# A change to a kernel

A Trainium2 kernel in raw Bass. Each change is traced through the code before it is run; then its result is given, and at the end why.

## The inputs

From the reference program:

~~~python
D_MODEL = 1024
BATCH = 1
SEQ = 512
DEPTH = 2
N_BRANCHES = 4
BRANCH_WIDTH = D_MODEL // 2
D_FF = 2816
ROPE_THETA = 10000.0
NORM_EPS = 1e-6
M2_HEAD_DIM = 64
M2_HEADS = BRANCH_WIDTH // M2_HEAD_DIM
M2_GROUPS = 2
M2_STATE = 64
M2_CONV = 4
M2_CHUNK = 128
M2_CONV_DIM = BRANCH_WIDTH + 2 * M2_GROUPS * M2_STATE
M2_IN = BRANCH_WIDTH + M2_CONV_DIM + M2_HEADS
S5_GROUP = 16
S5_GROUPS = BRANCH_WIDTH // S5_GROUP
S5_STATE = 64
S5_IN = BRANCH_WIDTH
DSA_HEAD_DIM = 64
DSA_HEADS = BRANCH_WIDTH // DSA_HEAD_DIM
DSA_IDX_HEADS = 4
DSA_IDX_DIM = 64
DSA_TOPK = 256
DSA_QBLOCK = 128
DSA_IN = 3 * BRANCH_WIDTH + DSA_IDX_HEADS * DSA_IDX_DIM + DSA_IDX_DIM + DSA_IDX_HEADS
HG_HEADS = 4
HG_KDIM = 128
HG_VDIM = BRANCH_WIDTH // HG_HEADS
HG_CHUNK = 32
HG_IN = 2 * HG_HEADS * HG_KDIM + 2 * BRANCH_WIDTH
D_IN = M2_IN + S5_IN + DSA_IN + HG_IN
IN_SPLITS = [M2_IN, M2_IN + S5_IN, M2_IN + S5_IN + DSA_IN]
kernel_name = "hybrid_gated_ssd_s5_dsa_hgrn2_macaron"
~~~

The reference program's inputs, by name, type and shape:

~~~text
x: float32 [1, 512, 1024]
positions: int32 [1, 512]
ffn1_norm: float32 [2, 1024]
ffn1_w1: float32 [2, 1024, 2816]
ffn1_w3: float32 [2, 1024, 2816]
ffn1_w2: float32 [2, 2816, 1024]
mix_norm: float32 [2, 1024]
w_in: float32 [2, 1024, 5708]
w_gate: float32 [2, 1024, 4096]
w_branch: float32 [2, 4, 512, 1024]
w_out: float32 [2, 1024, 1024]
m2_conv_w: float32 [2, 4, 768]
m2_conv_b: float32 [2, 768]
m2_dt_bias: float32 [2, 8]
m2_a_log: float32 [2, 8]
m2_d: float32 [2, 8]
m2_norm: float32 [2, 512]
s5_lam_re: float32 [2, 32, 64]
s5_lam_im: float32 [2, 32, 64]
s5_b_re: float32 [2, 32, 64, 16]
s5_b_im: float32 [2, 32, 64, 16]
s5_c_re: float32 [2, 32, 16, 64]
s5_c_im: float32 [2, 32, 16, 64]
s5_d: float32 [2, 512]
s5_log_dt: float32 [2, 32]
s5_w_glu: float32 [2, 512, 1024]
dsa_q_norm: float32 [2, 64]
dsa_k_norm: float32 [2, 64]
hg_gamma: float32 [2, 512]
hg_norm: float32 [2, 512]
ffn2_norm: float32 [2, 1024]
ffn2_w1: float32 [2, 1024, 2816]
ffn2_w3: float32 [2, 1024, 2816]
ffn2_w2: float32 [2, 2816, 1024]
~~~

## The kernel

This version passes the check below. Parts that the changes do not touch are left out, as marked.

~~~python
import math
import numpy as np
import concourse.bass as bass
from concourse import mybir
from contextlib import ExitStack
DEPTH, SEQ, DM, DFF = 2, 512, 1024, 2816
BW = DM // 2
P = 128
KT = DM // P
NB = SEQ // P
BT = BW // P
EPS = 1e-6
# ... lines 13 to 27 left out
TURN = {g: i for i, g in enumerate(ORDER)}
# ... lines 29 to 31 left out
LOTS_BY_PAIR = (1, 1, 1, 1) + (1, 1, 1, 1) + (2, 1, 1, 1) + (1, 1, 2, 1)
CONVS_BY_PAIR = {10: (0,), 11: (1,), 12: (2, 3), 13: (4,), 14: (5,)}
PICKS_BY_PAIR = (2, 2, 2, 2, 2, 2, 2, 2, 1, 1, 0, 0, 0, 0, 0, 0)
def script():
    def lots(*kinds):
        return [("lot", k, i) for k, n in kinds for i in range(n)]
    def take(fill, n):
        out = []
        while fill and (n > 0 or fill[0][0] == "merge"):
            n -= fill[0][0] != "merge"
            out.append(fill.pop(0))
        return out
    def weave(steps, fill):
        out, total, used = [], sum(step[0] != "merge" for step in fill), 0
        for i, step in enumerate(steps):
            upto = (i + 1) * total // len(steps)
            out += [step] + take(fill, upto - used)
            used = upto
        return out
    def merges(g, a=0, b=KT // 2):
        return [step for pair in range(a, b)
                for step in (("gate", g, 2 * pair), ("gate", g, 2 * pair + 1), ("branch", g, pair), ("merge", g, pair))]
    def topk(b, first, to):
# ... lines 55 to 63 stand in the diff
    fill = merges(1) + lots(("xbc", 6), ("z", 4))
    s += take(fill, 2) + [("att_start",), ("m2_dt",)] + topk(1, 4, 6) + take(fill, 2)
    picks = topk(1, 6, 8) + topk(2, 0, 8) + topk(3, 0, 8)
    late = []
    for u in range(PAIRS):
        some, picks = picks[:PICKS_BY_PAIR[u]], picks[PICKS_BY_PAIR[u]:]
        s += [("att", u)] + late + some + [("m2_conv", i) for i in CONVS_BY_PAIR.get(u, ())]
        step = take(fill, LOTS_BY_PAIR[u])
        late = [x for x in step if x[0] == "merge"]
        s += [x for x in step if x[0] != "merge"]
# ... lines 74 to 80 left out
    s += [("lot", "hf", 2), ("m2_square",), ("lot", "hf", 3), ("hg_init",), ("hg_gates", 0, 0), ("lot", "hq", 0), ("m2_norm",), ("lot", "hq", 1)]
    s += [("hg_gates", 0, 1), ("m2_end",), ("lot", "hq", 2), ("lot", "hq", 3), ("hg_start",), ("hg_gates", 0, 2)]
    fill = [("lot", "hg", 0), ("pair", "hv", 2)] + [("lot", "hg", i) for i in (1, 2, 3)] + merges(0)
# ... lines 84 to 94 left out
def mix_lots():
    lots = []
    for step in SCRIPT:
        if step[0] == "lot":
            lots.append(step[1:])
        elif step[0] == "pair":
            lots += [(step[1], step[2]), (step[1], step[2] + 1)]
        elif step[0] == "quad":
            lots += [(step[1], i) for i in range(4)]
        elif step[0] in ("glu", "out"):
            lots.append(step)
        elif step[0] in ("gate", "branch"):
            lots.append((step[0] + str(step[1]), step[2]))
# ... lines 108 to 112 left out
def outputs_of(kind):
    return 2 if kind == "glu" or kind.startswith("branch") else 1
# ... lines 115 to 119 left out
for _i, (_kind, _j) in enumerate(MIX):
# ... lines 121 to 132 left out
CON_SIZES = dict(ident=128, upper=512, blk=128, hgmask=128, hgreset=512, tvec=64, cnz=64, eye16=16,
# ... lines 134 to 141 left out
TILE = SEQ * 4
X_AT, H_AT, RING_AT = 0, 8, 24
MERGED_AT, YHL_AT, ARENA_AT = 48, 56, 64
CON_OFF = 97 * TILE + 96
def trunk(nc, x_in, positions, w_lots, par_in, s5_in, con_in, gamma_in, out, s5_taps, s5_ud, s5_wd):
    f32, f32r, i32, u32 = mybir.dt.float32, mybir.dt.float32r, mybir.dt.int32, mybir.dt.uint32
    ALU, ACT, AX = mybir.AluOpType, mybir.ActivationFunctionType, mybir.AxisListType
    MUL, ADD, SUB = ALU.mult, ALU.add, ALU.subtract
    AFT = ACT
    ctx = ExitStack()
    with ctx:
        def at(name, shape, dt, tile, byte=0):
            return nc.alloc_sbuf_tensor_at(name, shape, dt, offset=BASE + tile * TILE + byte)
# ... lines 155 to 172 left out
        roundc = at("roundc", [P, 1], f32, 0, tail + 704 + 2 * TILE)
# ... lines 174 to 177 left out
        rope_sin = at("rope_sin", [P, SEQ], f32, 0, tail + 96 + TILE)
        def C(name, a=0, b=None):
            k = CON_AT[name]
            return con[:, k + a:k + (CON_SIZES[name] if b is None else b)]
# ... lines 182 to 186 left out
        ident, ones = C("ident"), C("upper", P, 2 * P)
        small = at("small", [P, NB, 12], f32, 0, tail + 96 + 2 * TILE)
        small_t = at("small_t", [P, SEQ], f32, ARENA_AT + 31)
        m2_dt = at("m2_dt", [P, 3, NB, 8], f32, 0, tail + 288 + 2 * TILE)
        m2_ea = at("m2_ea", [P, 8], f32, 0, tail + 672 + 2 * TILE)
        A, M, Y = ARENA_AT, MERGED_AT, YHL_AT
        g_hi = at("g_hi", [P, 8, SEQ], f32r, M)
        g_lo = at("g_lo", [P, 8, SEQ], f32r, Y)
# ... lines 195 to 206 left out
        extra = -(-(tail + 704 + 2 * TILE + 32) // 32) * 32
        ones_r = at("ones_r", [P, P], f32r, 0, extra + 8 * TILE)
        s5_ca = at("s5_ca", [P, 2, 16, S5_Q + 1, 16], f32, A + 4)
        s5_pre = at("s5_pre", [P, 2, 4, 16, 32], f32, A + 13)
        s5_z = [at("s5_z%d" % i, [P, 2, 8, 32, 2], f32, t) for i, t in enumerate((M + 6, Y + 6, A + 13, A + 15))]
# ... lines 212 to 217 left out
        s5_bc = at("s5_bc", [P, 4, 16, 16], f32, 0, extra)
        s5_bp = at("s5_bp", [P, 2, 16, 32], f32, 0, extra + 2 * TILE)
        s5_bbp = at("s5_bbp", [P, 2, 16, 32], f32, 0, extra + 4 * TILE)
        s5_bb = at("s5_bb", [P, 2, 16, 16], f32, 0, extra + 6 * TILE)
        s5_tap = at("s5_tap", [P, 4, 2 * P], f32, 0, extra)
        s5_s = at("s5_s", [P, 2, S5_TILES, S5_CH + 1], f32, 0, extra)
        s5_uc = at("s5_uc", [P, 4, S5_Q, S5_CH], f32, A)
        s5_u = at("s5_u", [P, 32, S5_CH], f32, A + 27)
        s5_w = [[at("s5_w_re0", [P, 8, 64, 2], f32, M + 6), at("s5_w_re1", [P, 8, 64, 2], f32, 0, extra + 6 * TILE)],
                [at("s5_w_im%d" % e, [P, 8, 64, 2], f32, A + 17 + 2 * e) for e in range(2)]]
        s5_pr = at("s5_pr", [P, 4, 2 * SEQ], f32, M)
        s5_t = at("s5_t", [P, 32, P], f32, Y)
# ... lines 230 to 234 left out
        glu_y = [at("glu_y%d" % i, [P, SEQ], f32, A + t) for i, t in enumerate((3, 12))]
        da_mb = at("da_mb", [P, 1280], f32, A)
        da_st = at("da_st", [P, 32, 4], f32, A + 2, TILE // 2)
        da_m8 = at("da_m8", [P, 8], f32, A + 2, TILE // 2 + 512)
        da_p = at("da_p", [P, 4, SEQ], f32, A + 4)
        da_pt = at("da_pt", [P, 2, SEQ], f32, A + 8)
        da_qk = at("da_qk", [P, 8, SEQ], f32, A + 13)
        da_v = at("da_v", [P, NB, BW], f32, A + 21)
        da_qi = at("da_qi", [P, 2, SEQ], f32, A + 25)
        da_ki = at("da_ki", [P, SEQ], f32, 0, extra + 5 * TILE)
        da_s = at("da_s", [P, 4, SEQ], f32, A + 4)
# ... lines 246 to 252 stand in the diff
        m2_xdt = at("m2_xdt", [P, NB, BW], f32, A)
        m2_e = [at("m2_e%d" % i, [P, 1280], f32, A + (4, 4, 13, 13)[i], 5120 * (i % 2)) for i in range(4)]
        m2_dp = at("m2_dp", [P, NB, 64], f32, A + 3)
        acs_t = at("acs_t", [P, SEQ], f32r, A + 9)
        acs_r = at("acs_r", [P, SEQ], f32r, A + 23)
        acs_p = at("acs_p", [P, SEQ], f32, A + 24)
        acs_sel = at("acs_sel", [P, 8], f32r, 0, extra + 7 * TILE)
        m2_rs = at("m2_rs", [P, SEQ], f32, A + 9)
        m2_xc = [at("m2_xc%d" % i, [P, SEQ], f32, 0, extra + (4 + i) * TILE) for i in range(3)] \
            + [at("m2_xc%d" % (3 + i), [P, SEQ], f32, A + t) for i, t in enumerate((25, 26, 12))]
        m2_z = at("m2_z", [P, 4, SEQ], f32, 0, extra)
# ... lines 264 to 266 left out
        m2_t = [at("m2_t%d" % i, [P, SEQ], f32, A + t) for i, t in enumerate((31, 32, 23, 24))]
# ... lines 268 to 272 left out
        hlb = at("hlb", [P, 2, 4], f32, 0, extra + 7 * TILE + 32)
        hdec = at("hdec", [P, 2, NCH], f32, 0, extra + 7 * TILE + 64)
        hst = at("hst", [P, 2, 2, NB], f32, 0, extra + 7 * TILE + 192)
# ... lines 276 to 284 left out
        banks = nc.alloc_psum_tensor("bank", [P, 8, SEQ], f32)
        bank = [banks[:, i] for i in range(8)]
        STREAM = """raw_in0 raw_in1 raw_in2 raw_in3 hi_done lo_done out_done free0 free1 free2 free3 par_in sq_done
            sq_used sum_hi_done sum_lo_done sq_sums rstd_ready h_hi_done h_done silu_done gated_done g_hi_done g_done""".split()
        MIXED = """normed_ready h_step mg_hi_done mg_done s5_in s5_step s5_args s5_powers s5_phase s5_rot
            s5_aj s5_ca_ready s5_mag_ready s5_gen s5_tap_psum s5_tap_done s5_tap_d s5_tap_out s5_w_turned s5_w_out s5_w_in
            s5_u_out s5_u_in s5_bu s5_bu_used s5_state s5_taps_in s5_y s5_y2_act s5_y2_dve s5_back s5_y_used m2_zs
            gel_hi_done gel_done glu_y_done y_hi_done y_done small_psum small_done merge_used da_sq da_low da_ms
            da_ln da_rms da_shifted da_rope da_rot_done da_rel da_relu da_score da_logit da_max da_exp da_rec da_prob
# ... lines 294 to 299 left out
        S = {}
# ... lines 301 to 330 left out
        def split_hi(act, n0, it=0, taken=False):
# ... lines 332 to 337 left out
            act.activation(w_hi[:, s], raw[:, s], AFT.Copy).then_inc(S["hi_done"], 1)
        def split_lo(eng, n0, it=0):
# ... lines 340 to 343 left out
            eng.tensor_tensor(w_lo[:, s], raw[:, s], w_hi[:, s].bitcast(f32), SUB).then_inc(S["lo_done"], 1)
# ... lines 345 to 370 left out
        def _(pe):
# ... lines 372 to 422 left out
            def ffn(which, nb):
                n, g0 = nb, G(which)
                for th, J in enumerate(THIRDS):
# ... lines 426 to 535 left out
            def lot(kind, i):
                n = LOT_AT[(kind, i)]
                gemm_h(n, ready=("h_done", H(2 * KT)) if n == MIX0 + 4 else None)
            def out(i):
# ... lines 540 to 542 left out
                elif i > 1:
# ... lines 544 to 548 left out
            def glu(i):
                n = LOT_AT[("glu", i)]
# ... lines 551 to 553 left out
            def turn_small():
                wait_taken(pe, out_at("ks", 0))
                for b in range(NB):
                    m = pe.transpose(bank[7][:, 16 * b:16 * b + 12], small_t[64:76, P * b:P * (b + 1)],
                                     C("ident")[64:76, 64:76])
                m.then_inc(S["small_psum"], 1)
            def gate(g, i):
                gemm_h(LOT_AT[("gate%d" % g, i)])
            def branch(g, pair):
                n, ready = LOT_AT[("branch%d" % g, pair)], None
# ... lines 564 to 579 left out
            def s5_out(phase):
# ... lines 581 to 600 left out
            def s5_back():
                for f in range(2):
# ... lines 603 to 609 left out
                    m.then_inc(S["s5_back"], 1)
            def s5_end():
                pass
            def merge(g, pair):
                pass
            def glu_mul(i):
# ... lines 616 to 621 stand in the diff
                pass
            def da_rope(g, a, b):
                pass
            def da_norm(g):
                if g == 0:
                    pe.wait_ge(S["da_relu"], 12)
                else:
                    pe.wait_ge(S["da_ln"], 4)
                for j in range(4):
                    pe.wait_ge(S["da_low"], 4 * g + j + 1)
                    pe.matmul(bank[4 + j][:, :], blk_r[:, :], da_hi[g][j][:, :], start=True, stop=False)
                    pe.matmul(bank[4 + j][:, :], blk_r[:, :], da_lo[g][:, j], start=False, stop=True).then_inc(S["da_ms"], 1)
            def da_index(b):
                if b == 1:
                    pe.wait_ge(S["s5_y_used"], 4)
                    wait_taken(pe, out_at("ks", 0))
                    wait_taken(pe, out_at("qi", 1))
                else:
                    pe.wait_ge(S["da_relu"], 4 * (b - 1))
                for hh in range(4):
                    r = slice(64 * (hh % 2), 64 * (hh % 2) + 64)
# ... lines 643 to 656 left out
            def turn(u, e):
# ... lines 658 to 664 left out
                elif v:
# ... lines 666 to 706 left out
            def m2_acs(phase):
# ... lines 708 to 712 left out
                else:
                    pe.wait_ge(S["m2_acs_sum"], 1)
                    pe.wait_ge(S["m2_acs_hi"], 2)
                    for b in range(NB):
                        m = pe.transpose(bank[5][:, 8 * b:8 * b + 8], acs_p[0:8, P * b:P * (b + 1)],
                                         C("ident")[0:8, 0:8])
                    m.then_inc(S["m2_acs_turn"], 1)
            def m2_prep(phase):
# ... lines 721 to 733 left out
                for j in ((0,), (1,), (2, 3))[phase - 3]:
                    at_ = P * 2 if j == 3 else 0
                    for g in range(2):
# ... lines 737 to 739 left out
                        elif j < 3:
# ... lines 741 to 743 left out
            def decays(h):
# ... lines 745 to 747 left out
                elif h == 1:
# ... lines 749 to 756 left out
            def m2_pair(p):
# ... lines 758 to 760 left out
                elif p >= 2:
# ... lines 762 to 824 left out
                m.then_inc(S["hg_op"], 1)
            def hg_norm(h):
                pe.wait_ge(S["hg_o"], NB * (h + 1))
                for j in range(NB):
                    m = pe.transpose(bank[7][:, P * j:P * (j + 1)], he[:, h % 2, 1, P * j:P * (j + 1)], ident)
                m.then_inc(S["hg_turn"], 1)
# ... lines 831 to 837 stand in the diff
                         m2_dt=m2_dt_, m2_silu=m2_silu, m2_acs=m2_acs, m2_lead=m2_lead, m2_pair=m2_pair,
                         m2_norm=m2_norm, m2_end=m2_end, hg_start=hg_start, hg_gates=hg_gates, hg_head=hg_head,
                         hg_norm=hg_norm, hg_end=hg_end, hg_scale=hg_scale, hg_init=hg_init,
                         m2_square=m2_square)
            def mixing():
                for step in SCRIPT:
                    STEPS[step[0]](*step[1:])
# ... lines 845 to 853 left out
        def _(sp):
            upper, freq = CON_AT["blk"], CON_AT["invfreq"]
# ... lines 856 to 877 left out
            for layer in range(DEPTH):
# ... lines 879 to 963 left out
                sp.wait_ge(S["da_rope"], 4)
# ... lines 965 to 987 left out
        def _(pool):
# ... lines 989 to 998 left out
            def s5_matrices():
# ... lines 1000 to 1002 left out
                pool.tensor_tensor(s5_mag[:, :, :], s5_k[:, 12].unsqueeze(2).broadcast_to(wide),
                                   C("cnz").unsqueeze(1).broadcast_to(wide), MUL).then_inc(S["s5_mag_ready"], 1)
                for out, b, w in ((s5_bbp, s5_bp, 32), (s5_bb, s5_bc, 16)):
                    qre, qim = (s5_k[:, i].unsqueeze(2).broadcast_to([P, 16, w]) for i in (19, 20))
                    s5_products(out[:, 0], b[:, 0], qre, b[:, 1], qim, SUB)
                    s5_products(out[:, 1], b[:, 1], qre, b[:, 0], qim, ADD)
                for t in range(4):
# ... lines 1010 to 1014 left out
                    s5_products(s5_ca[:, 1, r], cre, an, cim, ar, SUB)
                pool.sem_inc(S["s5_ca_ready"], 1)
                for b in range(4):
# ... lines 1018 to 1023 left out
                    s5_products(pre[1], bim, ar, bre, an, SUB)
                pool.memset(s5_tap[:, :, 0:P], 0.0).then_inc(S["s5_gen"], 1)
            def mixing():
                pool.wait_ge(S["lo_done"], LOT(MIX0 + 4))
                for step in SCRIPT:
                    if step[0] == "lot":
                        after(*step[1:])
                    elif step[0] == "pair":
                        after(step[1], step[2])
                        after(step[1], step[2] + 1)
                    elif step[0] == "quad":
                        pool.wait_ge(S["lo_done"], LOT(LOT_AT[step[1:]] + 5))
                        for i in range(1, 4):
# ... lines 1037 to 1043 stand in the diff
                            pool.tensor_tensor(da_lo[g][:, j], da_t[g][:, j], da_hi[g][j][:, :].bitcast(f32), SUB) \
                                .then_inc(S["da_low"], 1)
                    elif step[0] in ("gate", "branch"):
                        after(step[0] + str(step[1]), step[2])
            for layer in range(DEPTH):
                OUT.layer = layer
                s5_matrices()
                mixing()
                if layer < DEPTH - 1:
                    pool.wait_ge(S["g_done"], G(1) + 1)
# ... lines 1054 to 1056 left out
        def _(act):
# ... lines 1058 to 1060 left out
            def tile_of(r, i, t):
# ... lines 1062 to 1064 left out
                act.activation(h_hi[:, i], x[:, i], AFT.Copy, scale=PC(GAIN[r], i)).then_inc(S["h_hi_done"], 1)
# ... lines 1066 to 1072 left out
            def rstd_of(r):
                if R(r):
                    act.wait_ge(S["sq_used"], KT * (R(r) + 1))
                    act.activation(sum_hi[:, :], sq_sum[:, :], AFT.Copy).then_inc(S["sum_hi_done"], 1)
# ... lines 1077 to 1080 left out
            def ffn(which, nb):
# ... lines 1082 to 1088 left out
                for th, J in enumerate(THIRDS):
                    def up(it, ahead=False):
                        for q in range(2):
# ... lines 1092 to 1100 left out
                            act.activation(g_hi[:, it * 2 + q], gated[:, q], AFT.Copy).then_inc(S["g_hi_done"], 1)
# ... lines 1102 to 1126 left out
            def trig():
                act.wait_ge(S["p_ang"], 2)
                act.activation(rope_sin[:, :], ang[:, 0], AFT.Sin, scale=C("sign", 0, 1)).then_inc(S["p_trig"], 1)
# ... lines 1130 to 1133 left out
            def s5_prepare(phase):
# ... lines 1135 to 1138 left out
                elif phase == 1:
# ... lines 1140 to 1145 left out
                elif phase == 2:
# ... lines 1147 to 1151 left out
                elif phase == 4:
                    act.wait_ge(S["s5_tap_psum"], 1)
                    act.wait_ge(S["s5_gen"], 1)
                    act.activation(s5_tap[:, :, P:2 * P], bank[4][:, :].rearrange("p (a b) -> p a b", b=P), AFT.Copy) \
                       .then_inc(S["s5_tap_done"], 1)
            def evac(dst, n, func=AFT.Copy, **kw):
# ... lines 1158 to 1162 left out
            def split_y(g, i, src, scale=1.0):
                if TURN[g]:
                    wait_out(act, out_at("branch%d" % ORDER[TURN[g] - 1], KT // 2 - 1, 1))
                act.activation(y_hi[:, i], src, AFT.Copy, scale=scale).then_inc(S["y_hi_done"], 1)
            def pair(kind, i):
                n, dst = LOT_AT[(kind, i)], da_v if kind == "v" else hv
                for half in range(2):
# ... lines 1170 to 1172 left out
                    act.activation(dst[:, 2 * half:2 * half + 2, P * i:P * (i + 2)], src, AFT.Copy) \
# ... lines 1174 to 1176 left out
            def lot(kind, i):
                n = LOT_AT[(kind, i)]
                if kind == "ks":
# ... lines 1180 to 1182 left out
                    act.activation(small_t[64:76, :], src[64:76, :], AFT.Copy)
                    act.activation(da_ki[0:64, :], src[0:64, :], AFT.Copy)
                    act.activation(da_ki[64:128, :], src[0:64, :], AFT.Copy).then_inc(S["free%d" % (t % 4)], 1)
                    split_hi(act, n + 4)
                elif kind in ("q", "k"):
# ... lines 1188 to 1190 left out
                elif kind == "qi":
                    evac(da_qi[:, i], n)
                elif kind == "xbc":
# ... lines 1194 to 1196 left out
                elif kind == "z":
                    evac(m2_z[:, i], n)
                elif kind == "hf":
# ... lines 1200 to 1202 left out
                elif kind == "hq":
# ... lines 1204 to 1206 left out
                elif kind == "hg":
# ... lines 1208 to 1211 left out
            def out_start(phase):
                for i in (range(KT - 2), range(KT - 2, KT))[phase]:
                    act.wait_ge(S["merge_used"], KT * (len(ORDER) - 1) + i + 1)
                    act.activation(mg_hi[:, i], merged[:, i], AFT.Copy).then_inc(S["mg_hi_done"], 1)
            def turn_small():
                act.wait_ge(S["small_psum"], 1)
                src = bank[7][:, 0:64].rearrange("p (b m) -> p b m", m=16)[:, :, 0:12]
                act.activation(small[:, :, :], src, AFT.Copy).then_inc(S["small_done"], 1)
            def gate(g, i):
                n = LOT_AT[("gate%d" % g, i)]
# ... lines 1222 to 1229 left out
            def branch(g, pair):
                split_hi(act, LOT_AT[("branch%d" % g, pair)] + 4)
            def merge(g, pair):
                pass
            def quad(kind, i):
                n = LOT_AT[(kind, i)]
                rstd_of(1)
                for k in range(KT):
# ... lines 1238 to 1244 left out
                    act.activation(h_hi[:, k], normed[:, k % 2], AFT.Copy).then_inc(S["h_hi_done"], 1)
# ... lines 1246 to 1249 left out
            def s5_out(phase):
                if phase:
                    for f in range(2):
                        act.wait_ge(S["s5_y"], f + 1)
                        act.activation(y_columns(f, 0), y_bank(f, 0), AFT.Copy).then_inc(S["s5_y2_act"], 1)
            def s5_back():
                pass
            def s5_end():
                for i in range(4):
                    f, a = i % 2, i // 2
                    act.wait_ge(S["s5_back"], f + 1)
# ... lines 1261 to 1266 left out
                    act.activation(gel_hi[:, i], gel[:, i % 2], AFT.Copy).then_inc(S["gel_hi_done"], 1)
            def glu(i):
                n = LOT_AT[("glu", i)]
                t = OUT[n] + 1
                wait_out(act, t)
                if i >= 2:
                    act.wait_ge(S["glu_y_done"], i - 1)
                act.activation(glu_th[:, i % 2], bank[t % 4][:, :], AFT.Tanh, scale=0.5).then_inc(S["free%d" % (t % 4)], 1)
                split_hi(act, n + 4)
            def glu_mul(i):
                pass
# ... lines 1278 to 1286 stand in the diff
            def da_square(g):
                if g:
                    act.wait_ge(S["gel_done"], 4)
                wait_taken(act, out_at("qk"[g], 3))
                for j in range(4):
                    act.activation(da_t[g][:, j], da_qk[:, 4 * g + j], AFT.Square).then_inc(S["da_sq"], 1)
            def da_rope(g, a, b):
                pass
            def da_norm(g):
                for j in range(4):
                    act.wait_ge(S["da_ms"], 4 * g + j + 1)
                    act.activation(da_t[g][:, j], bank[4 + j][:, :], AFT.Ln, scale=1.0 / 64, bias=epsc[:, :]) \
                       .then_inc(S["da_ln"], 1)
                for j in range(4):
                    act.wait_ge(S["da_ln"], 4 * g + j + 1)
                    act.activation(da_t[g][:, j], da_t[g][:, j], AFT.Exp, scale=-0.5).then_inc(S["da_rms"], 1)
            def da_index(b):
# ... lines 1304 to 1318 left out
            def scale(u):
                hp, b = UNITS[u]
                w = P * (b + 1)
                for v in (2 * u, 2 * u + 1):
                    act.wait_ge(S["da_rec"], v + 1)
                    act.activation(da_p[:, v % 4, 0:w], da_p[:, v % 4, 0:w], AFT.Copy, scale=da_st[:, v, 3:4]) \
                       .then_inc(S["da_prob"], 1)
            def copy(u, e):
# ... lines 1327 to 1331 left out
                act.activation(da_pt[:, e, 0:w], turn_bank(u, e)[:, 0:w], AFT.Copy).then_inc(S["da_pt_ready"], 1)
            def high_att(b, src=bank[7][:, :].rearrange("p (h t) -> p h t", t=P)):
                wait_out(act, out_at("branch%d" % ORDER[TURN[2] - 1], KT // 2 - 1, 1))
                act.activation(y_hi[:, :, P * b:P * (b + 1)], src, AFT.Copy).then_inc(S["y_hi_done"], 1)
# ... lines 1336 to 1339 left out
            def att(u):
# ... lines 1341 to 1345 left out
                if hp == 0 and b:
                    act.wait_ge(S["da_pv"], u)
                    if b == 1:
                        act.wait_ge(S["da_rot_done"], 8)
                        act.activation(da_o[:, :, :].rearrange("p h t -> p (h t)"), bank[7][:, :], AFT.Copy) \
                           .then_inc(S["da_o_done"], 1)
                    elif b == 2:
# ... lines 1353 to 1377 left out
            def m2_acs(phase):
                if phase == 0:
                    act.wait_ge(S["m2_acs_sum"], 1)
                    act.activation(acs_t[32:64, :], acs_p[32:64, :], AFT.Copy).then_inc(S["m2_acs_hi"], 1)
                    act.activation(acs_r[0:32, :], acs_p[0:32, :], AFT.Copy).then_inc(S["m2_acs_hi"], 1)
# ... lines 1383 to 1394 left out
            def m2_square():
# ... lines 1396 to 1399 left out
                act.activation(m2_sh[:, :], m2_t[0][:, :], AFT.Copy).then_inc(S["m2_sq"], 1)
# ... lines 1401 to 1416 left out
            def hg_gates(h, phase):
# ... lines 1418 to 1424 left out
                elif phase == 1:
# ... lines 1426 to 1434 left out
            def hg_head(h, phase):
                if phase == 0:
                    act.wait_ge(S["hg_ket"], h + 1)
                    act.activation(hken[:, :, :].rearrange("p a b -> p (a b)"), bank[5][:, :], AFT.Copy) \
                       .then_inc(S["hg_ken"], 1)
                elif phase == 2:
# ... lines 1441 to 1444 left out
                    act.wait_ge(S["hg_sq"], NB * (h + 1))
                    chain(act.activation(hst[:, h % 2, 1], hst[:, h % 2, 0], AFT.Ln, bias=epsc[:, :]))
                    act.activation(hst[:, h % 2, 1], hst[:, h % 2, 1], AFT.Exp, scale=-0.5).then_inc(S["hg_rms"], 1)
            def hg_norm(h):
                pass
            def hg_end(h):
# ... lines 1451 to 1457 stand in the diff
                         m2_dt=m2_dt_, m2_silu=m2_silu, m2_acs=m2_acs, m2_lead=m2_lead, m2_pair=m2_pair,
                         m2_norm=m2_norm, m2_end=m2_end, hg_start=hg_start, hg_gates=hg_gates, hg_head=hg_head,
                         hg_norm=hg_norm, hg_end=hg_end, hg_scale=hg_scale, hg_init=hg_init,
                         m2_square=m2_square)
            def mixing():
                for step, then in zip(SCRIPT, SCRIPT[1:] + [(None,)]):
# ... lines 1464 to 1466 left out
                    STEPS[step[0]](*step[1:])
            for layer in range(DEPTH):
# ... lines 1469 to 1471 left out
                else:
                    act.wait_ge(S["p_seq"], 2)
                    act.activation(warm, epsc, AFT.Copy)
                    act.wait_ge(S["par_in"], 16)
                    for k in range(KT):
                        act.wait_ge(S["c_x%d" % k], 16 if k == 0 or k % 2 else 32)
                        act.activation(h_hi[:, k], x[:, k], AFT.Copy, scale=PC(GAIN[0], k)).then_inc(S["h_hi_done"], 1)
                        if k == 0:
                            act.wait_ge(S["c_w0"], 16)
                        elif k % 2:
                            act.wait_ge(S["raw_in%d" % (k // 2)], 16)
                        act.activation(w_hi_k[:, k], raw_k[:, k], AFT.Copy).then_inc(S["hi_done" if k % 2 else "p_hi"], 1)
# ... lines 1484 to 1491 left out
        def _(dve):
# ... lines 1493 to 1506 left out
            def low_sum(r):
                V.wait_ge(S["sum_hi_done"], R(r))
                V.tensor_tensor(sum_lo[:, :], sq_sum[:, :], sum_hi[:, :].bitcast(f32), SUB).then_inc(S["sum_lo_done"], 1)
            def low(r, i):
                V.wait_ge(S["h_hi_done"], H(H_RAW[r] + i + 1))
                V.scalar_tensor_tensor(h_lo[:, i], x[:, i], PC(GAIN[r], i), h_hi[:, i].bitcast(f32), MUL, SUB) \
# ... lines 1513 to 1516 left out
            def normalise_h():
                low_sum(1)
                V.wait_ge(S["rstd_ready"], R(2))
                def rest(i):
                    V.wait_ge(S["h_hi_done"], H(2 * KT + i + 1))
                    V.tensor_tensor(h_lo[:, i], normed[:, i % 2], h_hi[:, i].bitcast(f32), SUB) \
# ... lines 1523 to 1543 left out
            def ffn(which, nb):
# ... lines 1545 to 1551 left out
                for th, J in enumerate(THIRDS):
                    def up(it, ahead=False):
                        for q in range(2):
# ... lines 1555 to 1567 left out
                            V.tensor_tensor(g_lo[:, it * 2 + q], gated[:, q], g_hi[:, it * 2 + q].bitcast(f32), SUB) \
# ... lines 1569 to 1607 left out
            def low_y(g, i, src, scale=None):
                V.wait_ge(S["y_hi_done"], BT * TURN[g] + i + 1)
                hi = y_hi[:, i].bitcast(f32)
                ins = TT(y_lo[:, i], src, hi, SUB) if scale is None else STT(y_lo[:, i], src, scale, hi, MUL, SUB)
                ins.then_inc(S["y_done"], 1)
            def lot(kind, i):
# ... lines 1614 to 1621 left out
            def out_start(phase):
                for i in (range(KT - 2), range(KT - 2, KT))[phase]:
                    V.wait_ge(S["merge_used"], KT * (len(ORDER) - 1) + i + 1)
                    V.wait_ge(S["mg_hi_done"], i + 1)
                    TT(mg_lo[:, i], merged[:, i], mg_hi[:, i].bitcast(f32), SUB).then_inc(S["mg_done"], 1)
            def turn_small():
                pass
            def gate(g, i):
                pass
            def branch(g, pair):
                pass
            def merge(g, pair):
                for e in range(2):
                    i = 2 * pair + e
                    tp, tg = out_at("branch%d" % g, pair, e), out_at("gate%d" % g, i)
# ... lines 1637 to 1647 left out
            def s5_prepare(phase):
                pw = lambda i: s5_pw[:, i]
                ends = lambda i: K(i).unsqueeze(2).broadcast_to([P, 16, S5_POW])
                powers = C("powers", 0, S5_POW).unsqueeze(1).broadcast_to([P, 16, S5_POW])
                if phase == 0:
# ... lines 1653 to 1657 left out
                    chain(TT(K(5), K(2), K(4), SUB))
# ... lines 1659 to 1662 left out
                    TT(pw(1), pw(1), pw(2), SUB).then_inc(S["s5_args"], 1)
                elif phase == 1:
                    wide = [P, S5_TILES, S5_CH]
                    turns = C("tvec").unsqueeze(1).broadcast_to(wide)
# ... lines 1667 to 1669 left out
                    chain(TT(K(8), K(6), K(7), SUB))
                    chain(TS(K(9), K(8), ROUND13, -ROUND13, ADD, ADD))
                    chain(TT(K(10), K(8), K(9), SUB))
# ... lines 1673 to 1676 left out
                    chain(TT(s5_sin[:, :, :], s5_sin[:, :, :], s5_cos[:, :, :], SUB))
# ... lines 1678 to 1694 left out
                    chain(TT(K(17), K(17), K(18), SUB))
                    chain(TT(K(19), K(15), K(14), MUL))
                    TT(K(20), K(17), K(14), MUL).then_inc(S["s5_aj"], 1)
                elif phase == 3:
# ... lines 1699 to 1706 left out
                elif phase == 4:
                    V.wait_ge(S["s5_tap_done"], 1)
                    for j in range(4):
                        tap = s5_tap[:, j, P:P + 16]
                        STT(tap, C("eye16"), PC("s5_d", j), tap, MUL, ADD).then_inc(S["s5_tap_d"], 1)
            def quad(kind, i):
                normalise_h()
            def s5_in_():
# ... lines 1715 to 1730 left out
                chain(TT(pr[2], pr[2], pr[3], SUB))
# ... lines 1732 to 1736 left out
                do(TT(s5_s[:, 0, :, 1:S5_CH + 1], rows(pr[1]), rows(pr[3]), SUB))
                do(TT(pr[0], pr[0], sn, MUL))
                chain(TT(pr[2], pr[2], cs, MUL))
                do(V.tensor_copy(blk_r[:, :], C("blk")))
                TT(s5_s[:, 1, :, 1:S5_CH + 1], rows(pr[0]), rows(pr[2]), ADD).then_inc(S["s5_state"], 1)
            def s5_out(phase):
# ... lines 1743 to 1746 left out
            def s5_back():
                pass
            def s5_end():
                for i in range(4):
                    V.wait_ge(S["gel_hi_done"], i + 1)
                    TT(gel_lo[:, i], gel[:, i % 2], gel_hi[:, i].bitcast(f32), SUB).then_inc(S["gel_done"], 1)
            def glu(i):
                pass
            def glu_mul(i):
                t = OUT[LOT_AT[("glu", i)]]
                wait_out(V, t)
                wait_taken(V, t + 1)
                if i >= 2:
                    V.wait_ge(S["y_done"], i - 1)
                STT(glu_y[i % 2][:, :], glu_th[:, i % 2], 1.0, bank[t % 4][:, :], ADD, MUL).then_inc(S["free%d" % (t % 4)], 1)
                wait_taken(V, t)
# ... lines 1763 to 1768 stand in the diff
                pass
            def da_rope(g, a, b):
                gain = ("q_norm", "k_norm")[g]
                V.wait_ge(S["da_shifted"], 16 * 4 * (g + 1))
                for j in range(a, b):
                    V.wait_ge(S["da_sq"], 8 * g + j + 1)
                    qk = da_qk[:, 4 * g + j]
                    do(STT(da_s[:, j], da_s[:, j], PR(gain + "_s"), rope_sin[:, :], MUL, MUL))
                    chain(STT(qk, qk, PR(gain), rope_cos[:, :], MUL, MUL))
                    TT(qk, qk, da_s[:, j], ADD).then_inc(S["da_rope"], 1)
            def da_norm(g):
                for j in range(4):
                    V.wait_ge(S["da_rms"], 4 * g + j + 1)
                    V.wait_ge(S["da_rope"], 4 * g + j + 1)
                    TT(da_qk[:, 4 * g + j], da_qk[:, 4 * g + j], da_t[g][:, j], MUL).then_inc(S["da_rot_done"], 1)
            def da_index(b):
                if b == 1:
                    V.wait_ge(S["small_done"], 1)
                    chain(V.tensor_copy(da_mb[:, 0:P], C("cmask")))
                w = P * (b + 1)
                scores = da_mb[:, DA_OFF[b]:DA_OFF[b] + w]
                for hh in range(4):
# ... lines 1791 to 1794 left out
                    elif hh < 3:
# ... lines 1796 to 1799 left out
                chain(TT(scores[:, P * b:w], scores[:, P * b:w], C("cmask"), ADD))
# ... lines 1801 to 1823 left out
            def low_att(b, src=bank[7][:, :].rearrange("p (h t) -> p h t", t=P)):
                V.wait_ge(S["y_hi_done"], BT * TURN[2] + b + 1)
                t = slice(P * b, P * (b + 1))
                TT(y_lo[:, :, t], src, y_hi[:, :, t].bitcast(f32), SUB) \
# ... lines 1828 to 1850 left out
            def m2_dt_():
# ... lines 1852 to 1856 left out
                TT(acs_sel[0:64, :], C("ident")[0:64, 0:8], C("ident")[0:64, 32:40], ADD).then_inc(S["m2_sel"], 1)
# ... lines 1858 to 1868 left out
            def m2_acs(phase):
                if phase == 0:
# ... lines 1871 to 1874 left out
                    TT(acs_r[32:64, :], acs_p[32:64, :], acs_t[32:64, :].bitcast(f32), SUB).then_inc(S["m2_acs_lo"], 1)
# ... lines 1876 to 1879 left out
            def m2_prep(phase):
# ... lines 1881 to 1885 left out
                for j in ((0,), (1,), (2, 3))[phase - 3] if phase > 2 else ():
                    for g in range(2):
                        V.wait_ge(S["m2_cbp"], 8 if j > 1 else 2 * j + g + 1)
                        w, at_ = SEQ - P * j, P * 2 if j == 3 else 0
                        TT(m2_cb[:, g, M2_OFF[j]:M2_OFF[j] + w], bank[6 + g][:, at_:at_ + w], C("upper", 0, w), MUL) \
# ... lines 1891 to 1893 left out
            def segments(h):
# ... lines 1895 to 1897 left out
                for j in range(NB):
                    ins = TS(m2_e[h % 4][:, M2_OFF[j]:M2_OFF[j] + SEQ - P * j], bank[4 + h % 2][:, P * j:SEQ],
                             D(2)[:, j, h:h + 1], 0.0, SUB, ALU.min)
# ... lines 1901 to 1923 left out
            def m2_square():
# ... lines 1925 to 1934 left out
                TT(m2_sl[:, :], m2_t[0][:, :], m2_sh[:, :].bitcast(f32), SUB).then_inc(S["m2_sum"], 1)
# ... lines 1936 to 1949 left out
            def hg_gates(h, phase):
# ... lines 1951 to 1961 left out
                elif phase == 1:
                    V.wait_ge(S["hg_lf"], h + 1)
                    V.tensor_tensor_scan(X[1], C("hgreset"), X[0], 0.0, MUL, ADD).then_inc(S["hg_cum"], 1)
                    V.wait_ge(S["hg_cum"], h + 1)
                    cum = chunks(X[1])
                    TT(chunks(X[3]), cum[:, :, HG_CHUNK - 1:HG_CHUNK].broadcast_to([P, NCH, HG_CHUNK]), cum, SUB) \
# ... lines 1968 to 1975 left out
            def hg_head(h, phase):
                if phase == 0:
                    V.wait_ge(S["hg_attp"], h + 1)
                    V.copy_predicated(hatt[:, :, :], C("hgmask").bitcast(u32).unsqueeze(1).broadcast_to([P, NB, P]),
                                      bank[4][:, :].rearrange("p (b q) -> p b q", q=P)).then_inc(S["hg_att"], 1)
                elif phase == 1:
# ... lines 1982 to 1999 left out
            def hg_norm(h):
                wait_taken(V, out_at("hg", h))
                chain(TS(hg[:, h], hg[:, h], 1.0, PC("hg_norm", h), ADD, MUL))
                V.wait_ge(S["hg_turn"], h + 1)
                TT(hf[:, h], bank[7][:, :], hg[:, h], MUL).then_inc(S["hg_yn"], 1)
            def hg_end(h):
# ... lines 2006 to 2012 stand in the diff
                         m2_dt=m2_dt_, m2_silu=m2_silu, m2_acs=m2_acs, m2_lead=m2_lead, m2_pair=m2_pair,
                         m2_norm=m2_norm, m2_end=m2_end, hg_start=hg_start, hg_gates=hg_gates, hg_head=hg_head,
                         hg_norm=hg_norm, hg_end=hg_end, hg_scale=hg_scale, hg_init=hg_init,
                         m2_square=m2_square)
            def mixing(layer):
                layer_at[0] = layer
                for step in SCRIPT:
                    STEPS[step[0]](*step[1:])
# ... lines 2021 to 2024 left out
            def angles():
# ... lines 2026 to 2031 left out
                pdo(V.tensor_scalar(ang[:, 0], ang[:, 2], C("invfreq", 0, 1), None, MUL))
# ... lines 2033 to 2046 left out
                for l in range(DEPTH):
                    ins = V.tensor_tensor(gtmp[:, 0, l], gam[:, l], gtmp[:, 2, 0], SUB)
# ... lines 2049 to 2060 left out
            for layer in range(DEPTH):
# ... lines 2062 to 2064 left out
                else:
                    def first_low(k):
                        low(0, k)
                        first_hi(V, k)
                        V.tensor_tensor(w_lo_k[:, k], raw_k[:, k], w_hi_k[:, k].bitcast(f32), SUB) \
# ... lines 2070 to 2083 left out
def kernel(**inputs):
# ... lines 2085 to 2089 left out
    def lots(w):
        L, K, M = w.shape
# ... lines 2092 to 2109 left out
    parts = dict(z=lots(w_in[:, :, 0:BW]), xbc=lots(w_in[:, :, BW:2 * BW + 256]), u=lots(w_in[:, :, s5:s5 + BW]),
                 q=lots(w_in[:, :, da:da + BW]), k=lots(w_in[:, :, da + BW:da + 2 * BW]),
                 v=lots(w_in[:, :, da + 2 * BW:da + 3 * BW]), qi=lots(w_in[:, :, da + 3 * BW:da + 3 * BW + 256]))
    ki = w_in[:, :, da + 3 * BW + 256:da + 3 * BW + 320]
    parts["ks"] = lots(_np.concatenate([ki, w_in[:, :, hg - 4:hg], w_in[:, :, s5 - 8:s5]], 2))
    for i, name in enumerate(("hq", "hf", "hv", "hg")):
        parts[name] = lots(w_in[:, :, hg + BW * i:hg + BW * (i + 1)])
    for g in range(4):
        parts["gate%d" % g] = lots(a["w_gate"][:, :, DM * g:DM * (g + 1)])
        w = lots(a["w_branch"][:, g])
        parts["branch%d" % g] = _np.concatenate([w[:, 0::2], w[:, 1::2]], 3)
    w = lots(a["s5_w_glu"])
    parts["glu"] = _np.concatenate([w[:, 0:4], w[:, 4:8]], 3)
# ... lines 2123 to 2143 left out
    for i, (name, perm) in enumerate((("s5_b_re", None), ("s5_b_im", None), ("s5_c_re", 1), ("s5_c_im", 1))):
# ... lines 2145 to 2157 left out
    put("blk", r[:, None] // 64 == r[None, :] // 64)
# ... lines 2159 to 2182 left out
~~~

## The check

Each version is built for the chip and then run in the instruction-level simulator with its race detector on. The run must end, and the outputs must be finite and agree with the reference within bounds. A version can fail by a data race, a semaphore race, a deadlock, NaN or inf, wrong values, a read of memory that it has not written, or a refusal by the build. The simulator fills memory that was never written with NaN and refuses most reads of bytes that still belong to an earlier tile. The race detector takes semaphore waits and drains, with what follows from them, as order. Queue order serves between TensorE's matmuls and transposes, except in the row-tile case below; on another engine it does not order a compute instruction's write after an earlier compute instruction's read, whatever the distance. It also counts as data races, when nothing orders them, two engines on one PSUM bank and 32-partition quadrant, reads included; two matmuls from different row tiles of one tiling mode into one bank and quadrant; and two Pool instructions in which different Q7 cores both read or both write the same 16 partitions, the cores being counted from each operand's start partition. A wait on an engine's compute instruction covers its earlier compute instructions. Most reads of SBUF or PSUM bytes last written under another tensor's name are refused, padding included.

## Change 1, to the kernel above

~~~diff
--- before.py
+++ after.py
@@ -55,9 +55,9 @@
         return [("da_topk", b, phase) for phase in range(first, to)]
     s = [("quad", "u", 0)] + lots(("ks", 1)) + [("lot", "q", 0), ("turn_small",)]
     s += [("lot", "q", 1), ("lot", "q", 2), ("s5_in",), ("lot", "q", 3), ("lot", "k", 0), ("s5_out", 0)]
-    s += [("lot", "k", 1), ("lot", "k", 2), ("s5_out", 1), ("da_square", 0), ("da_rope", 0, 0, 2), ("da_high", 0), ("lot", "qi", 0), ("s5_back",)]
-    s += [("s5_end",), ("lot", "qi", 1), ("da_rope", 0, 2, 4), ("lot", "k", 3), ("da_index", 1), ("da_square", 1), ("glu", 0)]
-    s += [("da_index", 2), ("glu_mul", 0), ("da_rope", 1, 0, 4), ("glu", 1), ("da_high", 1), ("da_index", 3)]
+    s += [("lot", "k", 1), ("lot", "k", 2), ("s5_out", 1), ("da_square", 0), ("da_high", 0), ("da_low", 0), ("da_rope", 0, 0, 2), ("lot", "qi", 0), ("s5_back",)]
+    s += [("s5_end",), ("lot", "qi", 1), ("da_rope", 0, 2, 4), ("lot", "k", 3), ("da_index", 1), ("da_square", 1), ("da_high", 1), ("glu", 0)]
+    s += [("da_index", 2), ("glu_mul", 0), ("da_rope", 1, 0, 4), ("glu", 1), ("da_low", 1), ("da_index", 3)]
     s += [("glu_end", 0), ("glu_mul", 1)]
     s += [("pair", "v", 0), ("glu_end", 1)] + topk(1, 0, 2) + [("da_norm", 0), ("glu", 2), ("glu_mul", 2), ("da_norm", 1)]
     s += [("glu", 3), ("glu_end", 2), ("glu_mul", 3)] + topk(1, 2, 4) + [("pair", "v", 2), ("m2_decay",), ("glu_end", 3)]
@@ -246,7 +246,7 @@
         da_t = [at("da_tq", [P, 4, SEQ], f32, 0, extra), at("da_tk", [P, 4, SEQ], f32, A + 8)]
         da_lo = [at("da_lo_q", [P, 4, SEQ], f32r, 0, extra), at("da_lo_k", [P, 4, SEQ], f32r, A + 8)]
         da_hi = [[at("da_hi%d" % j, [P, SEQ], f32r, t) for j, t in enumerate((Y + 2, Y + 3, Y + 6, Y + 7))],
-                 [at("da_hi%d" % (4 + j), [P, SEQ], f32r, A + 4 + j) for j in range(4)]]
+                 [at("da_hi%d" % (4 + j), [P, SEQ], f32r, t, b) for j, (t, b) in enumerate(((0, extra + 4 * TILE), (0, extra + 6 * TILE), (A + 23, 0), (A + 24, 0)))]]
         blk_r = at("blk_r", [P, P], f32r, 0, extra + 7 * TILE + 1024)
         da_r = at("da_r", [P, 4, SEQ], f32, A + 27)
         da_o = at("da_o", [P, 4, P], f32, 0, extra + 6 * TILE)
@@ -616,6 +616,8 @@
                 pass
             def glu_end(i):
                 pass
+            def da_low_(g):
+                pass
             def da_high_(g):
                 pass
             def da_square(g):
@@ -831,7 +833,7 @@
             def hg_end(h):
                 pass
             STEPS = dict(lot=lot, pair=pair, turn_small=turn_small, out=out, out_start=out_start, glu=glu, glu_mul=glu_mul, glu_end=glu_end,
-                         gate=gate, branch=branch, merge=merge, da_square=da_square, da_high=da_high_,
+                         gate=gate, branch=branch, merge=merge, da_square=da_square, da_high=da_high_, da_low=da_low_,
                          quad=quad, s5_in=s5_in_, s5_out=s5_out, s5_back=s5_back,
                          s5_end=s5_end, da_norm=da_norm, da_rope=da_rope, da_index=da_index, da_topk=da_topk, att_start=att_start,
                          att=att, att_end=att_end, m2_decay=m2_decay, m2_conv=m2_conv, m2_prep=m2_prep,
@@ -1037,7 +1039,7 @@
                             after(step[1], i)
                     elif step[0] in ("glu", "out"):
                         after(*step)
-                    elif step[0] == "da_high":
+                    elif step[0] == "da_low":
                         g = step[1]
                         for j in range(4):
                             pool.wait_ge(S["da_sq"], 8 * g + 4 + j + 1)
@@ -1278,9 +1280,9 @@
             def glu_end(i):
                 act.wait_ge(S["glu_y_done"], i + 1)
                 split_y(1, i, glu_y[i % 2][:, :], scale=0.5)
+            def da_low_(g):
+                pass
             def da_high_(g):
-                if g:
-                    act.wait_ge(S["da_rope"], 8)
                 for j in range(4):
                     act.wait_ge(S["da_sq"], 8 * g + j + 1)
                     act.activation(da_hi[g][j][:, :], da_t[g][:, j], AFT.Copy).then_inc(S["da_sq"], 1)
@@ -1451,7 +1453,7 @@
                 act.wait_ge(S["hg_yn"], h + 1)
                 split_y(3, h, hf[:, h], scale=0.5)
             STEPS = dict(lot=lot, pair=pair, turn_small=turn_small, out=out, out_start=out_start, glu=glu, glu_mul=glu_mul, glu_end=glu_end,
-                         gate=gate, branch=branch, merge=merge, da_square=da_square, da_high=da_high_,
+                         gate=gate, branch=branch, merge=merge, da_square=da_square, da_high=da_high_, da_low=da_low_,
                          quad=quad, s5_in=s5_in_, s5_out=s5_out, s5_back=s5_back,
                          s5_end=s5_end, da_norm=da_norm, da_rope=da_rope, da_index=da_index, da_topk=da_topk, att_start=att_start,
                          att=att, att_end=att_end, m2_decay=m2_decay, m2_conv=m2_conv, m2_prep=m2_prep,
@@ -1763,6 +1765,8 @@
                 V.sem_inc(S["glu_y_done"], 1)
             def glu_end(i):
                 low_y(1, i, glu_y[i % 2][:, :], 0.5)
+            def da_low_(g):
+                pass
             def da_high_(g):
                 pass
             def da_square(g):
@@ -2006,7 +2010,7 @@
                 low_y(3, h, hf[:, h], 0.5)
             layer_at = [None]
             STEPS = dict(lot=lot, pair=pair, turn_small=turn_small, out=out, out_start=out_start, glu=glu, glu_mul=glu_mul, glu_end=glu_end,
-                         gate=gate, branch=branch, merge=merge, da_square=da_square, da_high=da_high_,
+                         gate=gate, branch=branch, merge=merge, da_square=da_square, da_high=da_high_, da_low=da_low_,
                          quad=quad, s5_in=s5_in_, s5_out=s5_out, s5_back=s5_back,
                          s5_end=s5_end, da_norm=da_norm, da_rope=da_rope, da_index=da_index, da_topk=da_topk, att_start=att_start,
                          att=att, att_end=att_end, m2_decay=m2_decay, m2_conv=m2_conv, m2_prep=m2_prep,
~~~

### Trace

1. The hunks, in order.
 - Script: `("da_high", 0)` and a new `("da_low", 0)` go before `("da_rope", 0, 0, 2)`. `("da_high", 1)` moves ahead of `("glu", 0)`. `("da_low", 1)` takes the old place of `("da_high", 1)`.
 - Layout: `da_hi[1][0..3]` leave A+4..A+7 for extra+4 tiles, extra+6 tiles, A+23 and A+24, still `[P, SEQ]` f32r, one 2048-byte tile each.
 - PE: an empty `da_low_` and a `STEPS` entry.
 - Pool: the subtraction that writes `da_lo` now answers to `da_low`.
 - ScalarE: an empty `da_low_`; `act.wait_ge(S["da_rope"], 8)` leaves `da_high_`; a `STEPS` entry.
 - VectorE: an empty `da_low_` and a `STEPS` entry.

2. Does every engine know the new step? PE, ScalarE and VectorE dispatch through `STEPS`, and each gets `da_low=da_low_` beside the kept `da_high=da_high_`. Pool tests names one by one; `da_high` now matches no printed branch there and does nothing. No KeyError follows. `mix_lots` collects only the lot kinds, so lot numbers and banks stay the same.

3. Do the `da_sq` values still fit? For g=0 the squares raise it to 1..4 and `da_high_` to 5..8; for g=1 the squares give 9..12 and `da_high_` 13..16. ScalarE issues them in that order, since `da_square(1)` still comes just before `da_high(1)`. Pool waits `8 * g + 4 + j + 1`, so 13 for the first and 16 for the last tile of g=1. `da_rope(1)` on VectorE waits 9..12. All are met by one engine in sequence, and no count changes.

4. Can the removed `da_rope` wait be missed? It guarded A+4..A+7, which are the tiles of `da_s` (`[P, 4, SEQ]` at A+4), read by `da_rope`. With `da_hi[1]` elsewhere, nothing in `da_high_` writes A+4..A+7. The source `da_t[1]` at A+8..A+11 is covered by `da_sq >= 8 * g + j + 1`. The removal follows from the layout and closes there.

5. Step order for g=0: ScalarE still runs `da_square(0)` and then `da_high(0)`, with only the empty `da_rope` formerly between them. Pool still runs its subtraction after `after("k", 2)` and before `after("qi", 0)`. VectorE's `da_rope(0, 0, 2)` gains no wait. Nothing moves on any engine's real stream.

6. New tiles in the extra region. extra+4: `s5_s` starts at extra; if its chunk count is 64 (the `tvec` size) and its tiles 16, it has 2·16·65·4 = 8320 bytes, so 128 bytes reach into that tile. `da_tq` already lies over the rest of `s5_s`, and ScalarE's `s5_out(1)` waits `s5_y` before `da_square(0)`; `da_high(1)` comes later on ScalarE still. The later user `m2_xc0` belongs to the convolutions at `att` 10 and after.
 extra+6: `s5_w_re1` (2 tiles) is of the S5 part before that, and `da_o` is written only after `act.wait_ge(S["da_rot_done"], 8)`, which follows the PE sums of both groups. `blk_r` at extra+7 tiles+1024 and `da_ki` at extra+5 are not touched. The reads of the S5 tensors lie in lines left out; no overlap in time shows in the printed lines.

7. Tiles A+23 and A+24. `da_v = at("da_v", [P, NB, BW], f32, A + 21)` has 4·512·4 = 8192 bytes, which is A+21 to the end of A+24. Block 2 is the whole of A+23 and block 3 the whole of A+24. So `da_hi[1][2]` is exactly `da_v[:, 2]` and `da_hi[1][3]` exactly `da_v[:, 3]`. Is `da_v` written while those two are alive?

8. The script in the context lines answers it: `da_high(1)`, `glu 0`, `da_index 2`, `glu_mul 0`, `da_rope(1)`, `glu 1`, `da_low(1)`, `da_index 3`, `glu_end 0`, `glu_mul 1`, `pair v 0`, `glu_end 1`, top-k, `da_norm 0`, `glu 2`, `glu_mul 2`, `da_norm 1`. ScalarE's `pair` writes `da_v[:, 2 * half:2 * half + 2, P * i:P * (i + 2)]`. For `pair v 0` with half=1 these are blocks 2 and 3, columns 0..255: the first 1024 bytes per partition of A+23 and of A+24. `da_hi[1][2]` and `[3]` have two readers: Pool in `da_low(1)` and PE in `da_norm(1)`.

9. Is Pool's read ordered before that write? Pool runs `da_low(1)` after `after("glu", 1)`, raising `da_low` to 5..8. The printed part of ScalarE's `pair` has no wait on `da_low`; PE's `da_norm(1)` waits for it, but only later. An indirect way would be `lo_done`, through PE's product and the output wait. The lot order there is qi1, k3, glu0, glu1, v0, v1, glu2, glu3, v2, v3. ScalarE splits lot n+4 at lot n (`split_hi(act, n + 4)`), and the Pool wait `LOT(LOT_AT[...] + 5)` in `quad` fits the same lead. So the weights of v0 and v1 are split by Pool at qi1 and k3, both before `da_low(1)`. PE can therefore finish v0 and v1 without Pool having started `da_low(1)`.

10. Could another path close it? At `glu 1` ScalarE splits glu3, which needs raw data and a free slot, both depending on older lots. Pool's first `lo_done` after `da_low(1)` is for v2, at `pair v 0`. The outputs of v0 and v1 cannot depend on v2. VectorE's `glu_mul` and `da_rope` wait on `da_sq`, `da_shifted` and outputs, not on `da_low`. PE's `da_index(3)` waits `da_relu`. The first lines of `pair` are left out, but no printed edge runs from Pool's `da_low(1)` to the ScalarE copy. ScalarE and Pool are separate queues; the Trainium skill's architecture page says that engines run in parallel and synchronise only through semaphores. So the write after Pool's read is unordered: a data race on A+23 and A+24.

11. PE's read is a second fault. `da_norm(1)` waits `S["da_ln"]` at 4, which ScalarE raises in `da_norm(0)`, after `pair v 0` in its stream. So the copy into `da_v` has certainly finished when PE runs `pe.matmul(bank[4 + j][:, :], blk_r[:, :], da_hi[g][j][:, :], ...)` for j=2 and 3. Half of each operand was then last written under the name `da_v`, a read that the check refuses; without the refusal the key norms of these tiles would be wrong. `da_lo_k` at A+8 stays intact. The same placement also leaves a later hazard: PE reads `da_hi[1][2..3]` while the next `pair v 2` is some steps on, which hardly matters after this.

12. Ranking. Both faults come from `da_hi6` and `da_hi7` lying in `da_v`. The first meeting in the run is ScalarE's `da_v` copy at `pair v 0` against Pool's read in `da_low(1)`, with no semaphore between them by the printed lines; the race detector judges by order and not by timing, so a lucky schedule does not hide it. The PE read in `da_norm(1)` comes several steps later and would be refused as another tensor's bytes if the race were somehow ordered in the lines left out. The forecast is a data race first, with the foreign-bytes read as the close alternative.

Verdict before the run: it fails with a data race (chance of passing: 3 in 100).

### Result

The version failed with a data race.

~~~text
RaceCondition: Single-core race (core 0)
WRITE(da_v_127) without proper synchronization with prior op READ(da_hi6_141) which is Pool instruction #90, but this WRITE is only synchronized with Pool instructions through #85.
Prior Instruction I-12740 :  PL TensorTensor wait:S[da_sq]>=15 out=[dt.float32r@da_lo_k_134_set+1024:[[2048, 128], [1, 512]]] in=[dt.float32@da_tk_132_set+1024:[[2048, 128], [1, 512]], dt.float32@da_hi6_141_set:[[512, 128], [1, 512]]] op=AluOpType.subtract  update:S[da_low]++1
Current Instruction I-13841 : ACT Activation wait:S[out_done]>=89 out=[dt.float32@da_v_127_set+1024:[[2048, 128], [512, 2], [1, 256]]] in=[dt.float32@bank_set:[[4096, 128], [1, 512]], 0, 1, 0] func=ActivationFunctionType.Copy  update:S[free0]++1
~~~

## Trying a fix

Steps 7 to 10 found it. The prior read, Pool instruction 90, reads `da_hi6` (A+23) on `da_sq` >= 15 in `da_low` 1; the current ScalarE write is `pair v 0` with half=1, ordered only through Pool 85. `da_hi7` in A+24 has the same slip.

~~~diff
--- before.py
+++ after.py
@@ -247,5 +247,5 @@
         da_lo = [at("da_lo_q", [P, 4, SEQ], f32r, 0, extra), at("da_lo_k", [P, 4, SEQ], f32r, A + 8)]
         da_hi = [[at("da_hi%d" % j, [P, SEQ], f32r, t) for j, t in enumerate((Y + 2, Y + 3, Y + 6, Y + 7))],
-                 [at("da_hi%d" % (4 + j), [P, SEQ], f32r, t, b) for j, (t, b) in enumerate(((0, extra + 4 * TILE), (0, extra + 6 * TILE), (A + 23, 0), (A + 24, 0)))]]
+                 [at("da_hi%d" % (4 + j), [P, SEQ], f32r, t, b) for j, (t, b) in enumerate(((0, extra + 4 * TILE), (0, extra + 6 * TILE), (A + 6, 0), (A + 7, 0)))]]
         blk_r = at("blk_r", [P, P], f32r, 0, extra + 7 * TILE + 1024)
         da_r = at("da_r", [P, 4, SEQ], f32, A + 27)
@@ -1282,7 +1282,11 @@
                 split_y(1, i, glu_y[i % 2][:, :], scale=0.5)
             def da_low_(g):
-                pass
+                if g:
+                    act.wait_ge(S["da_rope"], 8)
+                    high_tiles(g, 2, 4)
             def da_high_(g):
-                for j in range(4):
+                high_tiles(g, 0, 2 if g else 4)
+            def high_tiles(g, first, to):
+                for j in range(first, to):
                     act.wait_ge(S["da_sq"], 8 * g + j + 1)
                     act.activation(da_hi[g][j][:, :], da_t[g][:, j], AFT.Copy).then_inc(S["da_sq"], 1)
~~~

Tiles 2 and 3 of group 1 return to A+6 and A+7, written after `da_rope` reaches 8 as before the change; nothing of theirs touches `da_v`. Tiles 0 and 1 stay early. `da_sq` still ends at 16, with 15 and 16 raised in `da_low` 1. The rope does not wait for them, so no cycle arises. The remaining risk is an unseen user of extra+4 or extra+6 before `da_norm` 1 has read them. Chance of passing: 80 in 100.

The patched version passed the check.

The pass confirms that tiles 2 and 3 at A+6 and A+7, written once `da_rope` is at 8, clear the message, and that no fault shows with tiles 0 and 1 at extra+4 and extra+6; it was not run on a chip. The patch cures the fault by ending the overlap with `da_v`. It gives up half of the change for group 1: two of the four `da_hi` copies stay in the old place, with the old tiles and the old wait.

## Why change 1 failed

Where two tensor names share memory, each read of the old contents must be ordered before the next write to the same bytes, and between engines that order comes from semaphores; the architecture page of the Trainium skill says that the engines run in parallel and synchronise only through semaphores. Before the change `da_hi[1]` lay at A+4 to A+7, outside `da_v`.

A chip would be harmed, by the code: PE's `da_norm(1)` waits `da_ln` 4, which ScalarE raises after `pair v 0`, so its read of `da_hi[1][2]` and `[3]` finds half of each replaced by `da_v` (not run).

The trace in hindsight. The forecast was right. Steps 7 to 10 decided it, and they hold: the byte overlap, the script order, and the absence of an edge from Pool's `da_low(1)` to the ScalarE copy. In step 3 the "still" is wrong: before the change five steps, from `glu 0` to `glu 1`, stood between `da_square(1)` and `da_high(1)`. Steps 9 and 10 rest on left-out lines, the start of `pair` and Pool's `after`; the message settles that doubt. Step 6 on the extra tiles rests on left-out S5 and `m2` lines; the patched version keeps `da_hi[1][0]` and `da_hi[1][1]` there and passed, which bears it out. Step 11's second fault, PE reading bytes last written as `da_v`, never showed in a run; the patched version removes it too, since no `da_hi` tile lies in `da_v`. Step 11's "later hazard" at `pair v 2` is false: ScalarE's `da_norm(1)` waits until `da_ms` is at 8, after PE's reads of `da_hi[1]`, and ScalarE comes to `pair v 2` only after that.

To carry over. When a buffer is moved to a new fixed address, add up the bytes of every tensor that overlaps it and find that tensor's writes to the shared bytes on both sides of the moved buffer's life. The first such write after the buffer is filled must be ordered after every read of the moved buffer, on each engine, by semaphore waits or a drain. The filling in turn must be ordered after the last use of what lay in those bytes before.
